# A change to a kernel

A Trainium2 kernel in Tile. Each change is traced through the code before it is run; then its result is given, and at the end why.

## The inputs

From the reference program:

~~~python
D_MODEL = 1024
BATCH = 1
SEQ = 512
DEPTH = 2
CHUNK = 64
N_MIXERS = 2
N_LAYERS_A = (DEPTH + 1) // 2
N_LAYERS_B = DEPTH // 2
A_HEADS = 8
A_HEAD_DIM = 64
A_V_DIM = 2 * A_HEAD_DIM
Q_BLOCK = 128
T5_BUCKETS = 32
T5_MAX_DIST = 1024
B_HEADS = 16
B_HEAD_DIM = D_MODEL // B_HEADS
LEFT_CHUNKS = 8
BAND = (LEFT_CHUNKS + 1) * CHUNK
MAX_REL = 256
N_EXPERTS = 16
N_GROUPS = 4
E_PER_GROUP = N_EXPERTS // N_GROUPS
TOPK_GROUPS = 1
TOP_K = 2
D_FF_EXPERT = 512
NORM_EPS = 1e-6
NEG_INF = -1e30
kernel_name = "hybrid_diffattn_chunkattn_grouped_moe"
_drawn_inputs = setup_inputs
def setup_inputs(seed: int = 0) -> dict:
    key = jax.random.key(seed)
    ks = jax.random.split(key, 24)
    D, F, E = D_MODEL, D_FF_EXPERT, N_EXPERTS
    nrm = lambda k, shape, s: jax.random.normal(k, shape, jnp.float32) * s
    gain = lambda k, shape: 1.0 + 0.02 * jax.random.normal(k, shape, jnp.float32)
    return {
        "x": nrm(ks[0], (BATCH, SEQ, D), 1.0),
        "c": nrm(ks[1], (BATCH, D), 1.0),
        "ada_w": nrm(ks[2], (DEPTH, D, 6 * D), 0.5 * D ** -0.5),
        "ada_b": nrm(ks[3], (DEPTH, 6 * D), 0.01),
        "norm_mix_g": gain(ks[4], (DEPTH, D)),
        "norm_ffn_g": gain(ks[5], (DEPTH, D)),
        "t5_bias": nrm(ks[6], (T5_BUCKETS, A_HEADS), 0.2),
        "a_w_qkv": nrm(ks[7], (N_LAYERS_A, D, 3 * D), D ** -0.5),
        "a_q_gain": gain(ks[8], (N_LAYERS_A, A_HEAD_DIM)),
        "a_k_gain": gain(ks[9], (N_LAYERS_A, A_HEAD_DIM)),
        "a_lambda": nrm(ks[10], (N_LAYERS_A, 4, A_HEAD_DIM), 0.1),
        "a_subln_g": gain(ks[11], (N_LAYERS_A, A_V_DIM)),
        "a_w_o": nrm(ks[12], (N_LAYERS_A, D, D), D ** -0.5),
        "b_w_qkv": nrm(ks[13], (N_LAYERS_B, D, 3 * D), D ** -0.5),
        "b_q_gain": gain(ks[14], (N_LAYERS_B, B_HEAD_DIM)),
        "b_k_gain": gain(ks[15], (N_LAYERS_B, B_HEAD_DIM)),
        "b_rel_bias": nrm(ks[16], (N_LAYERS_B, B_HEADS, 2 * MAX_REL + 1), 0.2),
        "b_w_o": nrm(ks[17], (N_LAYERS_B, D, D), D ** -0.5),
        "router_w": nrm(ks[18], (D, E), D ** -0.5),
        "router_bias": nrm(ks[19], (E,), 0.01),
        "moe_w_gate": nrm(ks[20], (DEPTH, E, D, F), D ** -0.5),
        "moe_w_up": nrm(ks[21], (DEPTH, E, D, F), D ** -0.5),
        "moe_w_down": nrm(ks[22], (DEPTH, E, F, D), F ** -0.5),
    }
def setup_inputs(seed=0):
    import zlib
    import numpy as np
    out = dict(_drawn_inputs(seed))
    spreads = {}
    factors = {'norm_mix_g': 4.612,
     'a_q_gain': 7.605,
     'a_k_gain': 5.93,
     'a_subln_g': 3.519,
     'b_q_gain': 8.0,
     'b_k_gain': 8.0,
     'b_rel_bias': 4.97}
    for name, (base, spread) in spreads.items():
        noise = np.random.default_rng([zlib.crc32(name.encode()), seed]).standard_normal(out[name].shape)
        drawn = base * np.exp(spread * noise) if base else spread * noise
        out[name] = __import__('jax').numpy.asarray(drawn.astype(out[name].dtype))
    for name, factor in factors.items():
        out[name] = (out[name] * factor).astype(out[name].dtype)
    return out
~~~

## The kernel

This version passes the check below. Parts that the changes do not touch are left out, as marked.

~~~python
import math
from contextlib import ExitStack
from itertools import islice
import numpy as np
import concourse.bass as bass
import concourse.tile as tile
from concourse import mybir
from concourse._compat import with_exitstack
F32 = mybir.dt.float32
F32R = mybir.dt.float32r
BF = mybir.dt.bfloat16
F16 = mybir.dt.float16
I32 = mybir.dt.int32
AF = mybir.ActivationFunctionType
OP = mybir.AluOpType
AX = mybir.AxisListType
PSUM = bass.MemoryType.PSUM
DRAM = bass.MemoryType.DRAM
D = 1024
S = 512
NT = S // 128
NE = 16
FF = 512
EPS = 1e-6
# ... lines 25 to 31 stand in the diff
class Ring:
    def __init__(self, nc, pool, tag, bufs):
        self.nc, self.pool, self.tag, self.bufs = nc, pool, tag, bufs
        self.todo, self.ready, self.live = [], [], []
    def add(self, items):
        self.todo.extend(items)
        self.pump()
    def pump(self):
        while len(self.live) < self.bufs and self.todo:
            ap = self.todo[0]
# ... lines 42 to 45 left out
            self.todo.pop(0)
# ... lines 47 to 52 left out
    def take(self):
        return self.ready.pop(0)
    def done(self, t):
        for v in self.live:
            if v[0] is t:
                v[1] = True
        while self.live and self.live[0][1]:
            self.live.pop(0)
        self.pump()
def run_streams(streams):
    live = [[g, float(tot), 0.0] for g, tot in streams]
# ... lines 64 to 78 left out
):
    nc = tc.nc
    V, A, P, G = nc.vector, nc.scalar, nc.tensor, nc.gpsimd
    ctx.enter_context(tc.manual_schedule())
    const = ctx.enter_context(tc.tile_pool(name="const", bufs=1))
    small = ctx.enter_context(tc.tile_pool(name="small", bufs=3))
    dram = ctx.enter_context(tc.tile_pool(name="dram", bufs=1, space=DRAM))
    ringp = ctx.enter_context(tc.tile_pool(name="ring", bufs=1))
    psum = ctx.enter_context(tc.tile_pool(name="psum", bufs=1, space=PSUM))
    def bank(tag, bufs):
        return psum.tile([128, 512], F32, tag=tag, name=tag, bufs=bufs)
    def bc_row(ap, off, n):
        return bass.AP(tensor=ap.tensor, offset=ap.offset + off, ap=[[0, 128], [1, n]])
    def col(ap, off, p, n=1):
        return bass.AP(tensor=ap.tensor, offset=ap.offset + off, ap=[[n, p], [1, n]])
    def flip(b):
        v = b.rearrange("p (t i) -> p t i", i=128)
        return bass.AP(tensor=v.tensor, offset=v.offset + 127, ap=[list(v.ap[0]), list(v.ap[1]), [-1, 128]])
    bg, fin_bg = [], []
    def bg_step(n=1, q=None):
        for _ in range(n):
            v = q if q is not None else fin_bg or bg
            if v:
                v.pop(0)()
    def rsqrt1(s0, s1, out, eng=V):
# ... lines 104 to 121 left out
        G.tensor_scalar(m, src, scale, eps, op0=OP.mult, op1=OP.add)
        G.tensor_scalar(y.bitcast(I32), m.bitcast(I32), -0.5, float(0x5F3759DF), op0=OP.mult, op1=OP.add)
        for _ in range(3):
# ... lines 125 to 129 left out
    def rsqrt(n, src, scale, eps, later=None, out=None):
# ... lines 131 to 148 left out
    xs = const.tile([128, NT, D], F32)
# ... lines 150 to 153 left out
    A.activation(cth, ccol, AF.Exp, scale=-1.0)
    V.tensor_scalar(cth, cth, 1.0, None, op0=OP.add)
    V.reciprocal(cth, cth)
    V.tensor_mul(csil, ccol, cth)
    R_A = 3
    ring = Ring(nc, ringp, "ring", R_A)
    def ada_item(l, g, j):
        return [bass.AP(tensor=ada_w.tensor, offset=ada_w.offset + (l * D + j) * 6 * D + g * 2048,
                        ap=[[8 * 6 * D, 128], [2048, 1], [1, 2048]])]
    def ada_item0(h, i):
        return [bass.AP(tensor=ada_w.tensor, offset=ada_w.offset + j * 6 * D + h * 512,
                        ap=[[8 * 6 * D, 128], [D, 2], [1, 512]]) for j in (2 * i, 2 * i + 1)]
    def qkv_item(w, blk, q):
# ... lines 167 to 174 stand in the diff
    BLOCKS += [("wo", 0, q) for q in range(4)]
    ADA_SEQ = [(0, 1), (0, 2), (1, 0), (1, 1), (1, 2)]
    def w_at(l, n):
        return (1, 0)[l] if 1 <= n <= 11 else 0
    ada_list = [(l, g, j) for l, g in ADA_SEQ for j in range(8)]
    ada_after = ([0, 4, 4, 4, 4, 4, 3, 3, 2, 2, 2, 0, 0, 0, 0, 0], [0, 0, 1, 1, 1, 1, 1, 2, 1, 0, 0, 0, 0, 0, 0, 0])
    ADA_ENG = dict(zip(ADA_SEQ, [(), (0, 1, 3, 4, 6, 7), (0, 2, 4, 6), (0, 3, 6), (0, 1, 3, 4, 6, 7)]))
    def w_item(l, b):
        kind, i, q = b
        if kind == "qkv":
# ... lines 185 to 187 left out
    def mixer_items(l):
        items = []
        for n in range(len(BLOCKS)):
            new = [ada_item(*al.pop(0)) for _ in range(ada_after[l][n])]
# ... lines 192 to 195 left out
    ring.add([ada_item0(0, i) for i in range(4)] + [w_item(0, BLOCKS[0])] + [ada_item0(1, i) for i in range(4)]
             + mixer_items(0))
# ... lines 198 to 204 left out
        for nb in range(2):
            square(t, nb, bank("s", 2))
    jp = const.tile([128, 128], I32)
    G.iota(jp, pattern=[[1, 128]], base=0, channel_multiplier=-1)
    ident = const.tile([128, 128], F32)
    V.tensor_scalar(ident, jp, 0.0, None, op0=OP.is_equal)
    before = const.tile([128, 128], F16)
    V.tensor_scalar(before, jp, 0.0, None, op0=OP.is_gt)
# ... lines 213 to 217 left out
    G.iota(slot1, pattern=[[1, 128]], base=1, channel_multiplier=0,
           allow_small_or_imprecise_dtypes=True)
# ... lines 220 to 229 left out
    G.iota(seq, pattern=[[1, NE]], base=0, channel_multiplier=0, allow_small_or_imprecise_dtypes=True)
# ... lines 231 to 254 left out
    def gains(rws, lamb, lpr):
        V.tensor_copy(rw[:, :, :NE], rws)
        V.scalar_tensor_tensor(gain, qg[:, :, 0:1], 0.125, qg[:, :, 1:2], op0=OP.mult, op1=OP.mult)
        V.tensor_scalar(subg, subg, 1.0 - lambda_init, None, op0=OP.mult)
# ... lines 259 to 261 left out
        A.activation(lam2[:, 2:4], lam2[:, 0:2], AF.Exp)
        V.tensor_sub(nlam, lam2[:, 3:4], lam2[:, 2:3])
        V.tensor_scalar(nlam, nlam, -lambda_init, None, op0=OP.add)
    modd = dram.tile([2, 6 * D], F32, name="modd")
    rowsA = dram.tile([8, RELW], F32, name="rowsA")
    rowsB = dram.tile([16, RELW], F32, name="rowsB")
    wsp = ctx.enter_context(tc.tile_pool(name="wsp", bufs=4))
    def split_half(raw, k, scale=None, eng=V, later=None):
        s = slice(1024 * k, 1024 * k + 1024)
# ... lines 271 to 277 stand in the diff
        else:
            later.append(lambda: eng.tensor_sub(lo, raw[:, s], hi.bitcast(F32)))
        return hi, lo
    mod_ps, adap = {}, []
    mcol = const.tile([128, 2, 4, 8], F32)
    pe_bg = []
    def cols(l, mr, at):
        cb = bank("tr", 2)
        for j in range(4):
            P.transpose(cb[:, 128 * j:128 * j + 128], mr[:, j:512:4], ident)
        for i, h, q in at:
            s = slice(4 * h, 4 * h + 4)
            if i % 2:
                V.scalar_tensor_tensor(mcol[:, l, i, s], cb[:, 32 * q:512:128], 1.0, (gmix if i == 1 else gffn)[:, l, s],
                                       op0=OP.add, op1=OP.mult)
            else:
                V.tensor_copy(mcol[:, l, i, s], cb[:, 32 * q:512:128])
    def ada_start(l, g):
        if 1 not in mod_ps and l:
            b = adap[1].tile([128, NT, 256], F32, tag="g1", name="adab", bufs=1)
            mod_ps[1] = b[:, 0:2, :].rearrange("p a b -> p (a b)")
            G.memset(mod_ps[1], 0.0)
        if 1 not in mod_ps:
            mod_ps[1] = adap[0].tile([128, 512], F32, name="adab")
            mod_ps[2] = adap[0].tile([128, 512], F32, tag="p", name="moda", bufs=4)
            for b in mod_ps.values():
                V.memset(b, 0.0)
# ... lines 305 to 310 stand in the diff
    def ada_first(h, i):
        raw = ring.take()
        t = raw.rearrange("p (j n w) -> p j n w", j=2, n=2)
        if 0 not in mod_ps:
            mod_ps[0] = bank("ada", 1)
        o = [mod_ps[0][64 * h + 32 * n:64 * h + 32 * n + 32, :] for n in range(2)]
        for j in range(2):
            for n in range(2):
                P.matmul(o[n], csil[:, 2 * i + j:2 * i + j + 1].to_broadcast([128, 32]), t[:, j, n, :],
                         start=(i == 0 and j == 0), stop=(i == 3 and j == 1))
            for n in range(2 if i == 3 and j == 0 else 0):
                q = 64 * n + 32 * h
                P.matmul(o[n], ones_f[q:q + 1, :].to_broadcast([1, 32]), mod_ps[1][q:q + 1, :],
                         start=False, stop=False)
        ring.done(raw)
        if i == 3:
            s = slice(64 * h, 64 * h + 64)
# ... lines 328 to 332 left out
    def ada_sum(l, g, v, w, last):
        first = 0 not in mod_ps
        if first:
            mod_ps[0] = bank("ada", 1)
        for n in range(4):
            wn = w[:, 512 * n:512 * n + 512] if v is not ones_f else w[n // 2][:, 512 * (n % 2):512 * (n % 2) + 512]
            P.matmul(mod_ps[0][32 * n:32 * n + 32, :], v.to_broadcast([128, 32]), wn, start=first, stop=last)
        if last:
            ada_end(l, g)
    def ada_next(l, g, j, acc):
        if ada_tot:
            ada_tot.pop()()
        t = ring.take()
        ej = ADA_ENG[l, g]
        if j == 4:
            ada_start(l, g)
        if j not in ej:
            ada_sum(l, g, csil[:, j:j + 1], t, j == 7)
            ring.done(t)
            return
# ... lines 353 to 367 stand in the diff
        ada_tot.append(lambda: ada_sum(l, g, ones_f, acc, j == 7))
    ada_tot = []
    def ada_end(l, g):
# ... lines 371 to 376 stand in the diff
            pe_bg.append(lambda: G.dma_start(
                bass.AP(tensor=modd.tensor, offset=modd.offset + l * 6 * D + g * 2048 + n * 512,
                        ap=[[512, 2], [1, 512]]), mr[32 * n:32 * n + 64:32, :]))
    def keep_busy(n):
        b = bank("s", 2)
        for t in range(n):
            P.matmul(b, ident, xs[:, t % NT, 0:512], start=True, stop=True)
    first_low = []
    def first_parts():
        raw = ring.take()
        parts = [split_half(raw, k, later=first_low) for k in range(2)]
        first_low.append(lambda: ring.done(raw))
        return parts
    def mixer(l, on_half, on_x, before_tail, tail_side, first):
        stk, st = ExitStack(), ExitStack()
        attk = stk.enter_context(tc.tile_pool(name="attk", bufs=1))
        att = st.enter_context(tc.tile_pool(name="att", bufs=1))
# ... lines 394 to 398 left out
        htp = hst.enter_context(tc.tile_pool(name="htp", bufs=1, side="right"))
# ... lines 400 to 410 left out
        while first_low:
            first_low.pop(0)()
        if l == 0:
            v0, v1 = (att.tile([128, NT * 256], F32, tag="v", name="v", bufs=2) for _ in range(2))
            oh, t5s = v0[0:32, 0:RELW], v0[0:32, RELW:RELW + 8]
            ra, rbt = v1[0:8, 0:RELW], v1[32:48, 0:RELW]
            rws = v1[:, RELW:RELW + 8 * NE].rearrange("p (j e) -> p j e", e=NE)
# ... lines 418 to 421 left out
            raw = ring.take()
            first = [split_half(raw, 0, eng=V)]
            cols_first(0)
        state = {}
        def load_split(i):
            raws, parts = [], []
            def piece(k):
# ... lines 429 to 438 stand in the diff
        cur = first
        state["cur"] = load_split(1)
        acc = [bank("mm", 2), bank("mm", 2), bank("s", 2), bank("s", 2)]
        raw0 = att.tile([128, NT, 256], F32, tag="g1", name="raw0", bufs=1)
        def acc_j(j):
            wh, wl = cur[j // 4]
            w = slice(256 * (j % 4), 256 * (j % 4) + 256)
            for t in range(NT):
                for i, (a, b) in enumerate(((hT_hi, wh), (hT_lo, wh), (hT_hi, wl))):
                    P.matmul(acc[t][:, :256], a[:, j, 128 * t:128 * t + 128], b[:, w],
                             start=(j == 0 and i == 0), stop=(j == 7 and i == 2))
        def turn_j(j):
            b = bank("o", 1) if j in (2, 5) else bank("tr", 2)
            for t in range(NT):
                P.transpose(b[:, 128 * t:128 * t + 128], xn[t][:, 512 * (j // 4) + j % 4:512 * (j // 4) + 512:4], ident)
# ... lines 454 to 478 left out
        for v in steps_:
# ... lines 480 to 485 left out
            elif v >= 10:
# ... lines 487 to 489 left out
        for t in range(NT):
            A.activation(raw0[:, t, :], acc[t][:, :256], AF.Copy)
        if l == 0:
            gains(rws, lamb, lpr)
            for o, n in ((0, 512), (512, 128)):
                b = bank("o", 1)
                P.matmul(b[0:8, :n], t5s, oh[:, o:o + n], start=True, stop=True)
                V.tensor_copy(ra[:, o:o + n], b[0:8, :n])
            G.dma_start(rowsA, ra)
            V.tensor_copy(rbt[:, 0:256], rbt[:, 256:257].to_broadcast([16, 256]))
            G.dma_start(rowsB, rbt)
        qkvT = {}
        def o_tiles(q, dt=F32R):
            return [attk.tile([128, 2, S], dt, tag=f"o{h}{q % 3}", name=f"o{h}{q % 3}") for h in range(2)]
        ada_acc = [t.rearrange("p a b -> p (a b)") for t in o_tiles(2, F32)]
        Tt = {}
        oT = {}
        def load_T(p):
            if p > 7:
                return
            n = 1 if l == 0 else 2
            rows = rowsA if l == 0 else rowsB
            for i in range(n):
                t = att.tile([128, 512], F32, tag="T", name="T", bufs=2 + 2 * l)
                G.memset(t[64:128, 448:512], NEG)
                o = rows.offset + (n * p + i) * RELW + 1
                G.dma_start(t[0:64, :], bass.AP(tensor=rows.tensor, offset=o, ap=[[1, 64], [1, 512]]))
                G.dma_start(t[64:128, 0:448], bass.AP(tensor=rows.tensor, offset=o + 64, ap=[[1, 64], [1, 448]]))
                Tt[p, i] = t
        def post_qk(i, q, raw):
            sq = htp.tile([128, NT, 256], F32, tag="big", name="big", bufs=4)
            A.activation(sq, raw, AF.Square)
            ss = small.tile([128, 16], F32, tag="ss", name="ss")
            bg.extend([lambda: None] * 9)
            bg.append(lambda: V.tensor_reduce(ss, sq.rearrange("p t (h d) -> p (t h) d", d=64),
                                              axis=AX.X, op=OP.add))
            r = rsqrt(16, ss, 1.0 / 64, EPS, later=bg)
# ... lines 527 to 545 stand in the diff
            def tick():
                nonlocal n_y
                n_y += 1
                bg_step(3)
                if pe_bg and n_y in (3, 6, 9):
                    pe_bg.pop(0)()
                if side and n_y >= slots_[-len(side)] and n_y in slots_:
                    side.pop(0)()
            if kind == "qkv":
                raw = (att if i == 2 else htp).tile([128, NT, 256], F32, tag="v" if i == 2 else "big", name="raw",
                                                    bufs=2 if i == 2 else 4)
            for t in range(NT):
                ts_ = slice(128 * t, 128 * t + 128)
                if kind == "qkv":
                    ps = bank("mm", 2)
                    k = 0
                    for j in range(8):
                        hi, lo = parts[j // 4]
                        w = slice(256 * (j % 4), 256 * (j % 4) + 256)
                        for a, b in ((hT_hi, hi), (hT_lo, hi), (hT_hi, lo)):
                            P.matmul(ps[:, :256], a[:, j, ts_], b[:, w], start=(k == 0), stop=(k == 23))
                            k += 1
                            if k == 24:
                                A.activation(raw[:, t, :], ps[:, :256], AF.Copy)
                            if k % 8 == 0:
                                tick()
                                yield 870.0
                else:
                    ohi, olo = oT[q]
                    for nb in range(2):
# ... lines 576 to 585 stand in the diff
                            on_half(t, nb, ps)
                            bg_step(5)
                        tick()
                        yield 1300.0
                        if q == 3:
                            on_x(t, nb)
            while side:
                side.pop(0)()
            while pe_bg and kind == "wo":
                pe_bg.pop(0)()
            state["cur"] = nxt
            if kind == "wo":
                if q == 3:
                    on_x(NT, 0)
            elif i == 2:
                qkvT[q, 2] = raw
            else:
                post_qk(i, q, raw)
        def flush_post():
# ... lines 605 to 607 left out
            i, q, raw = state.pop("post")
            tiles = []
            for pr in range(2):
                hi, lo = (att.tile([128, S], F32R, tag=f"{'qk'[i]}T{n}", name=f"{'qk'[i]}T{n}", bufs=3 - i)
# ... lines 612 to 630 left out
        def att_stream(q):
            v = qkvT[q, 2]
            ohi, olo = oT[q] = o_tiles(q)
            ob = {}
            def scores(pr, qt):
# ... lines 636 to 646 left out
                for m in range(2):
                    T = Tt[2 * q + pr, 0 if l == 0 else m]
                    p = att.tile([128, 512], F32, tag="p", name="p", bufs=4)
                    V.tensor_tensor_reduce(out=p[:, :nk], in0=pst[m][:, :nk], in1=T[:, 512 - nk:],
                                           scale=-1.0, scalar=3e38, op0=OP.add, op1=OP.min,
# ... lines 652 to 702 left out
            def finish_a(pr):
# ... lines 704 to 706 left out
                on = att.tile([128, 4, 128], F32, tag="on", name="on", bufs=1)
# ... lines 708 to 714 left out
                for t in range(NT):
                    fin_bg.append(lambda t=t: V.scalar_tensor_tensor(
                        on[:, t, :], on[:, t, :], r4[:, t:t + 1], subg, op0=OP.mult, op1=OP.mult))
                return on
            def parts_o(ohi, olo, pr, b):
                oh_ = ohi[:, pr, :].rearrange("p (t i) -> p t i", i=128)
                A.activation(oh_, flip(b), AF.Copy)
                V.tensor_sub(olo[:, pr, :].rearrange("p (t i) -> p t i", i=128), flip(b), oh_.bitcast(F32))
            def finish_b(ohi, olo, pr, on):
                if on is None:
                    return
                bg_step(len(fin_bg), fin_bg)
                b = bank("tr", 2)
                for t in range(NT):
                    P.transpose(b[:, 128 * t:128 * t + 128], on[:, t, :], ident)
                parts_o(ohi, olo, pr, b)
# ... lines 731 to 737 stand in the diff
                    scored[i - 1] = pr, qt, weigh(pr, qt, pl, st_)
                if fin:
                    wait -= 1
                    if wait == 0:
                        finish_b(*fin)
                        fin = None
                if i - 3 in turned_:
                    pr, qt, pT = turned_.pop(i - 3)
                    values(pr, qt, pT)
                    if qt == NT - 1:
                        fin, wait = (ohi, olo, pr, finish_a(pr)), 3
                if i - 2 in scored:
                    pr, qt, pl = scored.pop(i - 2)
# ... lines 751 to 756 left out
                yield 1.0
            state["fin"] = fin
        def att_cost():
            return 11.0
        idx = {b: n for n, b in enumerate(BLOCKS)}
# ... lines 762 to 781 stand in the diff
            run_streams(streams)
            for _ in main:
                pass
            flush_post()
            if n == 4:
                state["finish_b"](*state.pop("fin"))
            if n == 3:
                hst.close()
                before_tail()
        st.close()
# ... lines 792 to 798 stand in the diff
        return 1 if u and u not in TWO else 0
    def weights_items(l, ids, expert):
        def src(w, v):
            return w[l, v:v + 1] if v < NS else w[l, bass.ds(expert(v), 1)]
        def gu(w, v, h):
            return lambda: (v < NS or "t" in ids) and [src(w, v).rearrange("o (h p j) f -> p (o h) j f", p=128, j=4)[:, h]]
        def dn(v, h):
            return lambda: (v < NS or "t" in ids) and [src(moe_w_down, v).rearrange("o (p h d) f -> p (o h) d f", p=128, h=2)[:, h]]
        it = []
        for u in range(NU + 1):
            up, down = [], []
            if u < NU:
                k = "raw" if u in TWO else "gu"
                up = [(k, gu(w, v, h)) for w in (moe_w_gate, moe_w_up) for h in range(2) for v in UNITS[u]]
            if u:
                down = [("gu" if h < n_split(u - 1) else "dn", dn(v, h)) for h in range(2) for v in UNITS[u - 1]]
# ... lines 815 to 818 left out
    first = None
    for l in range(2):
        tp, mst, rst = (ExitStack() for _ in range(3))
        hs = dram.tile([S, D], F32, name=f"hs{l}")
        xb = dram.tile([S, D], F32, name=f"xb{l}")
        srw = small.tile([128, NE], F32, tag="srw", name="srw", bufs=2)
        rstd = small.tile([128, NT], F32, tag="rstd", name="rstd", bufs=2)
        T = {}
        def before_tail():
            T["ring"] = Ring(nc, mst.enter_context(tc.tile_pool(name="mring", bufs=1, side="right")), "mring", R_M)
            T["ss"] = small.tile([128, NT, 2], F32, tag="ssx", name="ssx")
            ring.add([a for _, a, w in items if w == 0])
            T["ring"].add([a for _, a, w in items if w == 1])
            if l == 0:
                ring.add([w_item(1, BLOCKS[0])] + mixer_items(1))
        split_q, down_q, open_ = [], [], []
        ids, rows_of = {}, {}
        def expert(v):
            if v not in rows_of:
                rows_of[v] = nc.values_load(ids["t"][0:1, v:v + 1], engines=[mybir.EngineType.SP], min_val=0, max_val=NE - 1)
            return rows_of[v]
        items = weights_items(l, ids, expert)
        pieces = list(items)
        def ring_of(w):
            return (ring, T["ring"], T.get("ring2"))[w]
        def pass_on():
            while pieces and pieces[0][0] == "dn":
                r = ring_of(pieces.pop(0)[2])
                down_q.append((r, r.take()))
        def split_next(eng=V, later=None):
            if open_:
                r, raw = open_.pop()
                split_q.append(split_half(raw, 1, eng=eng, later=later))
                if later is None:
                    r.done(raw)
                else:
                    later.append(lambda: r.done(raw))
                return
            pass_on()
            if pieces and pieces[0][0] == "gu":
                r = ring_of(pieces.pop(0)[2])
                raw = r.take()
                split_q.append(split_half(raw, 0, eng=eng, later=later))
                open_.append((r, raw))
        def raw_next():
            pass_on()
            k, _, w = pieces.pop(0)
# ... lines 866 to 868 left out
        def on_start():
            p = T["p"]
            T["rwa"] = p.tile([128, 8, 32], F32, name="rwa")
# ... lines 872 to 876 left out
        def on_half(t, nb, ps):
            A.activation(ps, xs[:, t, 512 * nb:512 * nb + 512], AF.Square, accum_out=T["ss"][:, t, nb:nb + 1])
        def on_cols(t, k):
            if k == 0:
                T["hT"] = T["p"].tile([128, 8, 128], F32, name="hTr", tag="hTr", bufs=1)
# ... lines 882 to 900 left out
        def on_router(t):
# ... lines 902 to 905 left out
            for j in range(8):
                P.matmul(T["lg"][32 * t:32 * t + 32, 0:128], T["rwa"][:, j, :], T["hT"][:, j, :],
                         start=(j == 0), stop=(j == 7))
        def on_x(t, nb):
            if t + nb == 0:
                on_start()
            elif nb:
# ... lines 913 to 915 left out
                T["keep"] = lambda: nc.sync.dma_start(xb[128 * t:128 * t + 128, :], xs[:, t, :])
                if t < NT - 1:
                    T.pop("keep")()
            elif t:
                on_cols(t - 1, 1)
                on_row(t - 1)
            if t == NT:
                on_router(NT - 1)
# ... lines 924 to 930 stand in the diff
        for _ in tail:
            pass
        lgb = bank("tr", 2)
        P.transpose(lgb[:, 0:128], T["lsb"], ident)
        keep_busy(5)
        sc = small.tile([128, NT, NE], F32, tag="sc", name="sc", bufs=1)
        E4 = [128, NT, NE]
        V.tensor_tensor(sc, lgb[:, 0:128].rearrange("p (t e) -> p t e", e=32)[:, :, :NE],
                        rstd[:, :, None].to_broadcast(E4), op=OP.mult)
        V.tensor_tensor(sc, sc, srw[:, None, :].to_broadcast(E4), op=OP.add)
        A.activation(sc, sc, AF.Exp, scale=-1.0)
        bg_step(len(late), late)
        tp.close()
        ast.close()
        rt = mst.enter_context(tc.tile_pool(name="route", bufs=1))
        g2 = rt.tile([128, D], F32, name="g2")
        sst = ExitStack()
        tmp = sst.enter_context(tc.tile_pool(name="tmp", bufs=1))
        V.tensor_scalar(sc, sc, 1.0, None, op0=OP.add)
# ... lines 950 to 982 left out
        V.tensor_scalar(top, rk, 2.0, None, op0=OP.is_lt)
# ... lines 984 to 995 left out
        idx = rt.tile([128, NU], I32, name="idx")
# ... lines 997 to 1019 left out
        def slots(u, i=True, w=True):
# ... lines 1021 to 1051 left out
        def scatter(ix, y, n=128):
            G.indirect_dma_start(out=xb, out_offset=bass.IndirectOffsetOnAxis(ap=ix[0:n], axis=0), in_=y[0:n],
                                 in_offset=None, bounds_check=S - 1, oob_is_err=False, compute_op=OP.add)
        slot_rows(0)
        slots(0, w=False)
        gather(0)
        sst.close()
        mp = mst.enter_context(tc.tile_pool(name="moe", bufs=1))
        b2 = bank("tr", 2)
        for t in range(NT):
            P.matmul(b2[:, 0:NE], ones_b, Mb[:, t, :], start=(t == 0), stop=(t == NT - 1))
        cnt = rt.tile([128, NE], F32, name="cnt")
        key = rt.tile([128, NE], F32, name="key")
        perm = rt.tile([128, NR, NR], F32, name="perm")
        place = rt.tile([128, NR], F32, name="place")
        less = rt.tile([128, NE], F32, name="less")
        flag = rt.tile([1, 1], I32, name="flag")
        gw = rt.tile(E4, F32, name="gw")
        gsum = rt.tile([128, NT], F32, name="gsum")
        def moved(src, n):
            s = mp.tile([128, n, NR, NR], F32, tag="y", name="moved", bufs=2)
            sh = [128, n, NR, NR]
            V.tensor_tensor(s, src[:, :, None, :].to_broadcast(sh), perm[:, None, :, :].to_broadcast(sh), op=OP.mult)
            V.tensor_reduce(src, s, axis=AX.X, op=OP.add)
        def places():
            V.tensor_copy(cnt, b2[:, 0:NE])
            V.scalar_tensor_tensor(key, cnt, -float(NE), seq, op0=OP.mult, op1=OP.add)
            sh = [128, NR, NR]
            k = key[:, NS:]
            V.tensor_tensor(perm, k[:, None, :].to_broadcast(sh), k[:, :, None].to_broadcast(sh), op=OP.is_lt)
            V.tensor_reduce(place, perm, axis=AX.X, op=OP.add)
            V.memset(less[:, 0:NS], 0.0)
            V.tensor_scalar(less[:, NS:], place, NL - 0.5, 64.0, op0=OP.is_gt, op1=OP.mult)
# ... lines 1085 to 1087 left out
        def order_experts():
            sh = [128, NR, NR]
            V.tensor_tensor(perm, seq[:, 0:NR, None].to_broadcast(sh), place[:, None, :].to_broadcast(sh), op=OP.is_equal)
# ... lines 1091 to 1119 left out
        def t_row(b, i, f):
            A.activation(f, b[:, 128 * (i % 4):128 * (i % 4) + 128], AF.Identity,
                         scale=mcol[:, l, 3, i:i + 1], bias=mcol[:, l, 2, i:i + 1])
        def t_parts(src, step=4):
            hi = mp.tile([128, 8, 128], F32R, tag="hgTh", name="hgTh")
            lo = mp.tile([128, 8, 128], F32R, tag="hgTl", name="hgTl")
# ... lines 1126 to 1182 left out
        def act2(t, u, pool):
            V.scalar_tensor_tensor(t, t, 0.5, u, op0=OP.mult, op1=OP.mult)
            return t
        def evac_y(w, banks, y):
            for nb in range(2):
                s = slice(512 * nb, 512 * nb + 512)
                V.scalar_tensor_tensor(y[:, s], banks[nb], w, g2[:, s], op0=OP.mult, op1=OP.mult)
            return y
        def overflow():
            cv = nc.values_load(flag[0:1, 0:1], min_val=-128, max_val=S)
            with tc.If(cv > 0):
                with tc.tile_pool(name="ovf", bufs=1) as op_:
                    gate_weights()
                    pe4 = op_.tile([128, NT], F32, name="pe4")
                    rm = op_.tile([128, 1], F32, name="rm")
                    ax4 = op_.tile([128, NT, 5], BF, name="ax4")
                    ixo = op_.tile([128, 1], I32, name="ixo")
                    wso = op_.tile([128, 1], F32, name="wso")
                    oho = mp.tile([128, NT, 128], BF, tag="heTh", name="oho")
                    hgo = mp.tile([128, D], F32, tag="y", name="hgo", bufs=2)
                    yo = mp.tile([128, D], F32, tag="hgTl", name="yo")
                    hTo = yo.rearrange("p (j i) -> p j i", i=128)
                    wbuf = [mp.tile([128, 512], F32, tag=f"spread{i}", name="wbuf") for i in range(2)]
                    G.memset(hgo, 0.0)
                    with tc.For_i(0, NE, 1) as ev:
                        V.tensor_copy(pe4, posm[:, :, bass.ds(ev, 1)])
                        V.tensor_scalar(rm, less[:, bass.ds(ev, 1)], -128.0, None, op0=OP.add)
                        V.tensor_scalar(pe4, pe4, rm, None, op0=OP.add)
                        V.tensor_copy(ax4, aux[:, :, bass.ds(ev, 1), :])
                        wsrc = [w[l, bass.ds(ev, 1)].rearrange("o (h p j) f -> p (o h) j f", p=128, j=4)
                                for w in (moe_w_gate, moe_w_up, moe_w_down)]
                        def piece(i, j, nb):
                            w = wbuf[(j + nb) % 2]
                            nc.sync.dma_start(w, wsrc[i][:, j // 4, j % 4, 512 * nb:512 * nb + 512])
                            return w
                        with tc.For_i(0, NT, 1):
# ... lines 1219 to 1228 left out
                            gb, ub = bank("mm", 2), bank("s", 2)
                            for i, bb in enumerate((gb, ub)):
                                for j in range(8):
                                    P.matmul(bb, hTo[:, j, :], piece(i, j, 0), start=(j == 0), stop=(j == 7))
                            heo = act2(act1(gb, mp, "hgTf", 1), ub, mp)
                            heTo = t_mid(heo, mp)
                            ob = [bank("o", 1), bank("ada", 1)]
                            for j in range(4):
                                for nb in range(2):
                                    P.matmul(ob[nb], heTo[:, j, :], piece(2, j, nb), start=(j == 0), stop=(j == 3))
                            scatter(ixo, evac_y(wso, ob, yo))
                            V.tensor_scalar(pe4, pe4, -128.0, None, op0=OP.add)
        def load_rows():
            for t in range(NT):
                nc.sync.dma_start(xs[:, t, :], xb[128 * t:128 * t + 128, :])
        TILES = [(t, nb) for nb in range(2) for t in range(NT)]
        ysplit, cb = {}, {}
        def split_y(e, banks):
            y = mp.tile([128, D], F32, tag="y", name="y", bufs=2)
            hi = wsp.tile([128, D], F32R, tag="whi", name="whi")
            lo = wsp.tile([128, D], F32R, tag="wlo", name="wlo")
            for nb in range(2):
                s = slice(512 * nb, 512 * nb + 512)
                V.scalar_tensor_tensor(y[:, s], banks[nb], wsl[:, e:e + 1], g2[:, s], op0=OP.mult, op1=OP.mult)
                A.activation(hi[:, s], y[:, s], AF.Copy)
                V.tensor_sub(lo[:, s], y[:, s], hi[:, s].bitcast(F32))
            ysplit[e] = (hi, lo)
        def combine(e, tiles):
            for c in tiles:
                t, nb = c
                if e == PAIR[0]:
                    n = TILES.index(c) // 2
                    cb[c] = bank(("mm", "s", "tr", "o" if c == TILES[6] else "ada")[n], 2 if n < 3 else 1)
                for k in range(2):
                    P.matmul(cb[c], spread[e][:, t, :], ysplit[e][k][:, 512 * nb:512 * nb + 512],
# ... lines 1264 to 1278 left out
        split_next(later=low)
        split_next(later=low)
# ... lines 1281 to 1283 left out
        slots(1, w=False)
# ... lines 1285 to 1290 left out
        for e in range(NU + 1):
# ... lines 1292 to 1305 left out
            if e:
                f = t_mid(he.pop(e - 1), mp)
                heT[e - 1] = [f]
                if n_split(e - 1):
                    hi, lo = (mp.tile([128, 2, 128], F32R, tag=f"heT{n}", name=f"heT{n}") for n in "hl")
# ... lines 1311 to 1329 left out
            parts = [split_q.pop(0) for _ in range(2 * n_split(e - 1))]
            yb2 = []
            for nb in range(2):
                b = bank("o" if nb == 0 else "ada", 1)
                w = slice(512 * nb, 512 * nb + 512)
                for j, (wh, wl) in enumerate(parts):
                    three(b, hT_[1][:, j, :], hT_[2][:, j, :], wh[:, w], wl[:, w], j == 0, False)
                for j in range(len(parts), 4):
                    c = slice(D * (j % 2) + 512 * nb, D * (j % 2) + 512 * nb + 512)
                    if two:
                        pair(b, hT_[0][:, j, :], [v[:, c] for _, v in raws[2 * (j // 2):2 * (j // 2) + 2]], j == 0, j == 3)
                    else:
                        P.matmul(b, hT_[0][:, j, :], raws[j // 2 - len(raws)][1][:, c], start=(j == 0), stop=(j == 3))
                yb2.append(b)
            for r, wd in raws:
                r.done(wd)
            while len(split_q) < 4 and (open_ or pieces and pieces[0][0] != "raw"):
                split_next()
            next_slots(e)
            if e - 1 in PAIR:
                split_y(e - 1, yb2)
            else:
                y = mp.tile([128, D], F32, tag="y", name="y", bufs=2)
                evac_y(wsl[:, e - 1:e], yb2, y)
                if two:
                    scatter(idx[:, e - 1:e], y, 64)
                    scatter(idx2[:, TWO.index(e - 1):TWO.index(e - 1) + 1], y)
                else:
                    scatter(idx[:, e - 1:e], y)
            if e == NU - 2:
                load_rows()
        combine(PAIR[0], TILES[6:])
        for c in TILES:
            combine(PAIR[1], [c])
            t, nb = c
            s = slice(512 * nb, 512 * nb + 512)
            V.tensor_add(xs[:, t, s], xs[:, t, s], cb.pop(c))
            if l == 0:
                square(t, nb, mp.tile([128, 512], F32, tag="th", name="sq", bufs=2))
            else:
                nc.sync.dma_start(out.rearrange("b (t p) d -> p (b t) d", p=128)[:, t, s], xs[:, t, s])
        first = first_parts() if l == 0 else None
        rst.close()
        mst.close()
def _t5_onehot():
    rel = np.arange(RELW) - S
    nb, mx = 16, 8
# ... lines 1377 to 1386 left out
def kernel(**inputs):
# ... lines 1388 to 1394 left out
    for name in _INS + ["t5_onehot"]:
        a = np.ascontiguousarray(ins[name])
        arrays[f"in_{name}_dram"] = a
        args.append(nc.dram_tensor(f"in_{name}_dram", a.shape, mybir.dt.from_np(a.dtype),
                                   kind="ExternalInput").ap())
    for i, (shape, dtype) in enumerate(_OUTS):
        args.append(nc.dram_tensor(f"out_{i}_dram", shape, mybir.dt.from_np(np.dtype(dtype)),
                                   kind="ExternalOutput").ap())
# ... lines 1403 to 1406 left out
~~~

## The check

Each version is built for the chip and then run in the instruction-level simulator with its race detector on. The run must end, and the outputs must be finite and agree with the reference within bounds. A version can fail by a data race, a semaphore race, a deadlock, NaN or inf, wrong values, a read of memory that it has not written, or a refusal by the build. The simulator fills memory that was never written with NaN and refuses most reads of bytes that still belong to an earlier tile. Tile gives a tile its slot at its first write; tiles of one tag take their slots in the order in which the code first writes them, while other ready work may be reordered; a deadlock over slots is found when the kernel is built.

## Change 1, to the kernel above

~~~diff
--- before.py
+++ after.py
@@ -25,7 +25,7 @@
 NEG = -1e30
 RELW = 640
 NS = 2
-NP = 3
+NP = 4
 NL = NE - NS - 2 * NP
 NR = NE - NS
 OOB = 1024.0
@@ -167,8 +167,8 @@
         return [bass.AP(tensor=w.tensor, offset=w.offset + 512 * h * 3 * D + blk * D + q * 256,
                         ap=[[4 * 3 * D, 128], [3 * D, 4], [1, 256]]) for h in range(2)]
     def wo_item(w, q):
-        return [bass.AP(tensor=w.tensor, offset=w.offset + q * 256 * D,
-                        ap=[[D, 128], [128 * D, 2], [1, D]])]
+        return [bass.AP(tensor=w.tensor, offset=w.offset + q * 256 * D + 512 * nb,
+                        ap=[[D, 128], [128 * D, 2], [1, 512]]) for nb in range(2)]
     BLOCKS = []
     for q in range(4):
         BLOCKS += [("qkv", 0, q), ("qkv", 1, q), ("qkv", 2, q)]
@@ -271,7 +271,8 @@
         hi = wsp.tile([128, 1024], F32R, tag="whi", name="whi")
         lo = wsp.tile([128, 1024], F32R, tag="wlo", name="wlo")
         if scale is not None:
-            G.tensor_mul(raw[:, s], raw[:, s], scale)
+            r3 = raw[:, s].rearrange("p (j f) -> p j f", j=2)
+            V.tensor_mul(r3, r3, scale[:, None, 512 * k:512 * k + 512].to_broadcast([128, 2, 512]))
         A.activation(hi, raw[:, s], AF.Copy)
         if later is None:
             eng.tensor_sub(lo, raw[:, s], hi.bitcast(F32))
@@ -305,6 +306,7 @@
             nc.sync.dma_start(mod_ps[1][0:128:32, :],
                               bass.AP(tensor=ada_b.tensor, offset=ada_b.offset, ap=[[512, 4], [1, 512]]))
             return
+        assert not pe_bg
         G.dma_start(mod_ps[1][0:128:32, :],
                     bass.AP(tensor=ada_b.tensor, offset=ada_b.offset + l * 6 * D + g * 2048,
                             ap=[[512, 4], [1, 512]]))
@@ -353,15 +355,12 @@
         cj = csil[:, j:j + 1]
         for k in range(2):
             w = t[:, 1024 * k:1024 * k + 1024]
-            if k == 0:
-                if j == ej[0]:
-                    V.tensor_scalar(acc[k], w, cj, None, op0=OP.mult)
-                else:
-                    V.scalar_tensor_tensor(acc[k], w, cj, acc[k], op0=OP.mult, op1=OP.add)
+            if j != ej[0]:
+                V.scalar_tensor_tensor(acc[k], w, cj, acc[k], op0=OP.mult, op1=OP.add)
+            elif k:
+                A.activation(acc[k], w, AF.Copy, scale=cj)
             else:
-                A.activation(acc[k] if j == ej[0] else w, w, AF.Copy, scale=cj)
-                if j != ej[0]:
-                    G.tensor_add(acc[k], acc[k], w)
+                V.tensor_scalar(acc[k], w, cj, None, op0=OP.mult)
         ring.done(t)
         if j < ej[-1]:
             return
@@ -371,6 +370,7 @@
         mr = mod_ps[1]
         V.tensor_add(mr, mod_ps.pop(0), mr)
         at = (((1, 2), (0, 0)), ((2, 2),), ((3, 0),))[g]
+        pe_bg.append(lambda: None)
         pe_bg.append(lambda: cols(l, mr, [(i, h, q + h) for i, q in at for h in range(2)]))
         if g:
             n = 2 * g - 2
@@ -429,10 +429,7 @@
                 if k == 0:
                     raws.append(ring.take())
                 raw = raws[0]
-                if BLOCKS[i][0] == "wo":
-                    parts.append(split_half(raw, k, state["g1"], eng=(G if k else V)))
-                else:
-                    parts.append(split_half(raw, k, eng=(V if k else G)))
+                parts.append(split_half(raw, k, state["g1"] if BLOCKS[i][0] == "wo" else None))
                 if k == 1:
                     ring.done(raw)
             return parts, piece
@@ -527,19 +524,64 @@
             v3 = raw.rearrange("p t (h d) -> p (t h) d", d=64)
             bg.append(lambda: V.tensor_mul(v3, v3, r[:, :, None].to_broadcast([128, 16, 64])))
             state["post"] = (i, q, raw)
+        wo_raw, wo_parts = {}, {}
+        def wo_split(q, nb):
+            if nb == 0:
+                wo_raw[q] = ring.take()
+            wo_parts[q, nb] = split_half(wo_raw[q], nb)
+            if nb == 1:
+                ring.done(wo_raw.pop(q))
+        def wo_block():
+            wo_split(2, 0)
+            todo = {3: (0, 1), 8: (1, 1), 10: (2, 1)}
+            nxt = load_split(15)
+            n_y = 0
+            for nb in range(2):
+                ns = slice(512 * nb, 512 * nb + 512)
+                for t2 in range(0, NT, 2):
+                    banks = [bank("mm", 2) for _ in range(2)]
+                    for q in range(3):
+                        hi, lo = wo_parts[q, nb]
+                        ohi, olo = oT[q]
+                        for t, ps in zip((t2, t2 + 1), banks):
+                            ts_ = slice(128 * t, 128 * t + 128)
+                            k = 0
+                            for j in range(2):
+                                w = slice(512 * j, 512 * j + 512)
+                                for a, b in ((ohi, hi), (olo, hi), (ohi, lo)):
+                                    P.matmul(ps, a[:, j, ts_], b[:, w], start=(q == 0 and k == 0), stop=(q == 2 and k == 5))
+                                    k += 1
+                            if q == 2:
+                                V.tensor_mul(ps, ps, state["g1"][:, ns])
+                                V.tensor_add(xs[:, t, ns], xs[:, t, ns], ps)
+                            n_y += 1
+                            bg_step(3)
+                            if pe_bg and n_y % 3 == 0:
+                                pe_bg.pop(0)()
+                            if n_y in todo:
+                                wo_split(*todo[n_y])
+                            if n_y in (14, 22):
+                                nxt[1](n_y // 22)
+                            yield 1300.0
+            state["cur"] = nxt
         def main_block(n):
             kind, i, q = BLOCKS[n]
+            if kind == "wo" and q < 3:
+                yield from wo_block()
+                return
             parts, _ = state["cur"]
-            nxt = load_split(n + 1) if n + 1 < len(BLOCKS) else None
+            nxt = load_split(n + 1) if n + 1 < 12 else None
             adas = [ada_list.pop(0) for _ in range(ada_after[l][n])]
             w_side = [lambda k=k: nxt[1](k) for k in range(2)] if nxt else []
+            if n == 11:
+                w_side = [lambda k=k: wo_split(k, 0) for k in range(2)]
             side = []
             side += [lambda a=a: ada_next(*a, ada_acc) for a in adas]
             o = w_at(l, n)
             side[o:o] = w_side
-            if not nxt:
+            if kind == "wo":
                 side = list(tail_side)
-            slots_ = [1, 3, 5, 7, 9, 11] if kind == "qkv" else [1, 3, 4, 5, 6] if nxt else [1, 3]
+            slots_ = [1, 3, 5, 7, 9, 11] if kind == "qkv" else [1, 3]
             if len(side) > len(slots_):
                 slots_ = [1, 3, 4, 5, 7, 8, 9, 11]
             n_y = 0
@@ -576,10 +618,11 @@
                         ps = bank("mm", 2)
                         k = 0
                         ns = slice(512 * nb, 512 * nb + 512)
+                        hi, lo = parts[nb]
                         for j in range(2):
-                            hi, lo = parts[j]
+                            w = slice(512 * j, 512 * j + 512)
                             for a, b in ((ohi, hi), (olo, hi), (ohi, lo)):
-                                P.matmul(ps, a[:, j, ts_], b[:, ns], start=(k == 0), stop=(k == 5))
+                                P.matmul(ps, a[:, j, ts_], b[:, w], start=(k == 0), stop=(k == 5))
                                 k += 1
                         V.tensor_add(xs[:, t, ns], xs[:, t, ns], ps)
                         if q == 3:
@@ -731,7 +774,7 @@
             state["finish_b"] = finish_b
             steps = [(pr, qt) for pr in range(2) for qt in range(NT)]
             scored, turned_, fin = {}, {}, state.pop("fin", None)
-            wait = 3
+            wait = 3 if q < 3 else 2
             for i in range(len(steps) + 3):
                 if i - 1 in scored:
                     pr, qt, pl, st_ = scored[i - 1]
@@ -762,20 +805,20 @@
         groups = []
         for q in range(4):
             groups.append([idx["qkv", i, q] for i in range(3)])
-        groups.append([idx["wo", 0, q] for q in range(3)])
+        groups.append([idx["wo", 0, 0]])
         load_T(0)
         groups[0] = groups[0][1:]
         post_qk(0, 0, raw0)
         for n, ns in enumerate(groups):
             main = main_stream(ns)
-            held = 3 if l == 0 and n == 4 else 0
-            streams = [(islice(main, 24 - held) if held else main, 4 * 2600.0 * len(ns) * ((1.15 if l else 0.95) if n == 4 else 1.0))]
+            held = 7 if l == 0 and n == 4 else 0
+            streams = [(islice(main, 24 - held) if held else main, 4 * 2600.0 * (3 * (1.15 if l else 0.95) if n == 4 else len(ns)))]
             if 1 <= n <= 4:
                 streams.append((att_stream(n - 1), att_cost()))
             if n == 3:
                 while ada_tot:
                     ada_tot.pop()()
-                while pe_bg:
+                while l and pe_bg:
                     pe_bg.pop(0)()
                 state["g1"] = att.tile([128, D], F32, tag="g1", name="g1", bufs=1)
                 G.dma_start(state["g1"], bc_row(modd, l * 6 * D + 2 * D, D))
@@ -792,7 +835,7 @@
         return stk, main_stream([idx["wo", 0, 3]])
     UNITS = [(v,) for v in range(NS + NL)]
     for i in range(NP):
-        UNITS.insert(NS + 3 * i, (NS + NL + i, NE - 1 - i))
+        UNITS.insert(NS + 2 * i, (NS + NL + i, NE - 1 - i))
     NU = len(UNITS)
     TWO = [u for u in range(NU) if len(UNITS[u]) == 2]
     def n_split(u):
@@ -924,7 +967,7 @@
                 T["lsb"] = T["p"].tile([128, 128], F32, name="lsb")
                 A.activation(T["lsb"], T["lg"][:, 0:128], AF.Copy)
                 late.pop(0)()
-        ast, tail = mixer(l, on_half, on_x, before_tail, 2 * [split_next], first)
+        ast, tail = mixer(l, on_half, on_x, before_tail, 2 * [lambda: split_next(G)], first)
         T["ring2"] = Ring(nc, rst.enter_context(tc.tile_pool(name="mring2", bufs=1, side="right")), "mring2", R_N)
         T["ring2"].add([a for _, a, w in items if w == 2])
         T["p"] = tp.enter_context(tc.tile_pool(name="trans", bufs=1, side="right"))
~~~

### Trace

**Step 1. Hunks.**
- `NP` 3→4: `NL`, `UNITS`, `TWO`.
- `wo_item`: two [128,2,512] pieces, one per column half.
- `split_half`: the scale multiply moves from G to V, with a broadcast.
- `ada_start`: `assert not pe_bg`.
- `ada_next`: first products on V and A, all accumulation on V.
- `ada_end`: one empty `pe_bg` entry.
- `load_split`: one split call, `g1` only for wo.
- New `wo_split`/`wo_block`: tags "whi"/"wlo", ring slots, banks "mm", reads of `oT[0..2]`, updates of `xs`.
- `main_block`: wo q<3 goes to `wo_block`; block 11 does two `wo_split`; new weight indexing for q=3.
- `att_stream`: `wait` starts at 2 for q=3.
- Groups: `held` 3→7, stream cost, `while l and pe_bg`.
- `UNITS` insertion stride 2; tail split on G.

**Step 2. Expert counts.** `NL = 16-2-8 = 6`, so 8 single units. The pairs are (8,15), (9,14), (10,13), (11,12), inserted at 2, 4, 6, 8; `NU` = 12 and all sixteen positions appear once. `less` marks places above 5.5, which are the eight paired experts. An excess past 64 goes to `overflow`. `PAIR` and `next_slots` are left out.

**Step 3. wo layout.** Half k of the raw tile holds columns 512k..512k+511 for j=0,1. `w = slice(512*j, ...)` with `parts[nb]` and `a[:, j, ts_]` pairs row block 128j with its weights. The scale view [128,2,512] uses `scale[:, None, 512k:...]`, the same columns. V reads and writes SBUF in F32, which is legal. The contraction agrees.

**Step 4. Can the new assert fire?** In layer 0, `ada_after` gives 4 items in blocks 1 to 5. Block 2 holds j=4..7 of (0,1) at ticks 1,7,9,11; j=7 is in `ej`, so the sum is deferred to block 3 tick 1. There `ada_end` adds three entries, popped at ticks 3, 6, 9. Block 4 tick 1 (j=4 of (0,2)) finds the list empty. (0,2) ends at block 4 tick 11 and its entries leave in block 5. (1,0) j=4 comes at block 6 tick 3, list empty. (1,0) ends at block 7 tick 3, with two entries leaving at 6 and 9; (1,1) j=4 is at block 9 tick 5. In layer 1, j=4 of (1,2) is in block 6, long after (1,1)'s entries. The assert holds.

**Step 5. `while l and pe_bg`: can g1 be read before it is written?** `modd` offset 2D is written by (0,1)'s entry, popped in block 3. The `g1` DMA is emitted before block 9. The removed flush had nothing to flush in layer 0.

**Step 6. "whi"/"wlo" with 4 slots.** Block 11 holds two parts and adds (0,0), (1,0). `wo_split(2,0)` and, at `n_y`=3, (0,1) take block 11's slots. (1,1) at `n_y`=8 takes (0,0)'s slot, last read in yields 7 and 8. (2,1) at 10 takes (1,0)'s, last read in 9 and 10. The wo3 halves at 14 and 22 take (2,0)'s, last read at 12, and (0,1)'s, last read at 20. Each reuse follows the last read.

Ring: wo0, wo1, wo2 occupy three slots and are done at 3, 8, 10; wo3 is taken at 14. That holds too.

**Step 7. Is `oT[2]` complete when `wo_block` reads it?** In layer 0 its pr=1 part is written by the `finish_b` carried in `fin`, now at i=1 of `att_stream(3)`. `wo_block` yields in the order nb, t2, q, t: q=0 at 1-2, q=1 at 3-4, q=2 at 5-6. The selection code of `run_streams` is left out. If it advances the stream with the smallest fraction, main gains 1300/29640 = 0.044 per yield and the attention stream 1/11 = 0.091; i=1 is emitted about when main has done three yields, before the fifth. That fits, and it explains the change from 3 to 2.

**Step 8. What happens to `oT[0]` when `oT[3]` is written?** `o_tiles` uses `tag=f"o{h}{q % 3}"` from `attk`, `bufs=1`. So `oT[3]` and `oT[0]` share one slot per h, "o00" and "o10". The old order finished q=0 in the first 8 of 24 yields. The new one reads `oT[0]` in four rounds: yields 1-2, 7-8, 13-14 and 19-20.

When is `oT[3]` first written? In `att_stream(3)`, step index 3 is (pr 0, qt 3). Its `values` run at i=6, where `fin, wait = (...), 3` is set after that iteration's decrement. Decrements at i=7, 8, 9 bring `finish_b` at i=9. In layer 0 `parts_o` then writes `ohi` with `A.activation(oh_, flip(b), AF.Copy)` and `olo` with `V.tensor_sub`. The stream's last i is 10, so both writes are emitted inside the stream.

**Step 9. Where is main at that point?** For l=0 and n=4, `held = 7` and `islice(main, 24 - held)` gives 17 yields. Only after `run_streams` ends does `for _ in main: pass` emit yields 18 to 24. Yields 19 and 20 are `P.matmul(ps, a[:, j, ts_], ...)` with `ohi, olo = oT[0]`. They come after the write of `oT[3]`, however `run_streams` picks, since the attention stream must be exhausted first.

**Step 10. Does anything break the cycle?** `oT[3]` needs the slot that `oT[0]` gives up only after all its readers, yields 19 and 20 included. Those matmuls use two "mm" banks. With two slots, the banks of round 4 wait for round 3's `V.tensor_mul`/`V.tensor_add`. Round 3's q=2 yields are 17 and 18; yield 18 is held, so its V operations are emitted after the blocked `V.tensor_sub` of `parts_o`. V is a strict FIFO queue by the Trainium skill's TensorE page, and the kernel enters `tc.manual_schedule()`, so traced order is kept. V waits for the `oT[0]` slot, the slot waits for P, and P waits for a bank that V must empty. Had ready work been free to move past the blocked writes, the matmuls could in principle run first; that is the only escape, and manual order speaks against it.

**Step 11. Layer 1, for comparison.** There main gains 1300/35880 = 0.036 per yield, and `oT[3]` is first written by `finish_a` at i=6, which starts at 0.545, after about 16 yields. Yields 19 and 20 are still to be emitted. The fault is not confined to layer 0, which comes first.

**Step 12. Remaining places.** `split_next(G)` subtracts SBUF from SBUF on G, which is legal. `A.activation(acc[k], w, AF.Copy, scale=cj)` uses a [128,1] scale. `V.tensor_mul(ps, ps, g1)` has one PSUM input. `state["cur"] = nxt` hands wo3's two halves to block 15.

**Step 13. Weighing.** Layout, assert, weight slots and `oT[2]` order hold. The reuse of the single "o00"/"o10" slots by `oT[3]` while yields 19 and 20 still have to read `oT[0]` is a slot cycle in layer 0, independent of the unseen stream picker. The forecast is a deadlock over slots, found when the kernel is built.

Verdict before the run: it deadlocks (chance of passing: 13 in 100).

### Result

The version deadlocked.

~~~text
DeadlockException: Deadlock detected!
Tile ring_3707 (needed by I-3708, InstDMACopy from kernel.py::50) is waiting for a slot of tag 'ring' (without tag= or offset=, a tile's tag is its name) of pool 'ring' (bufs=3); all of that tag's slots are held by ring_3281, ring_3399, ring_3444.
Tile o00_3237 (needed by I-3628, InstActivation from kernel.py::764) is waiting for a slot of tag 'o00' (without tag= or offset=, a tile's tag is its name) of pool 'attk' (bufs=1); all of that tag's slots are held by o00_893.
If the tiles on a line above must be live at the same time, raise bufs= for their tag or give some of them another tag.
  line 1446, in kernel: with _tile.TileContext(nc) as tc:
~~~

## Trying a fix

Steps 8 to 10 of the trace found this fault: `o00_3237` is `oT[3]`, first written by I-3628 in `parts_o`, and `o00_893` is `oT[0]`, still read at yields 19 and 20. The wait of `ring_3707` likely only follows. A repair must read `oT[0]` earlier; no extra SBUF is then needed.

~~~diff
--- before.py
+++ after.py
@@ -534,12 +534,12 @@
         def wo_block():
             wo_split(2, 0)
-            todo = {3: (0, 1), 8: (1, 1), 10: (2, 1)}
+            todo = {3: (0, 1), 12: (1, 1), 14: (2, 1)}
             nxt = load_split(15)
             n_y = 0
-            for nb in range(2):
+            for nb, t2s, qs in ((0, (0,), (0, 1, 2)), (1, (0, 2), (0,)), (0, (2,), (0, 1, 2)), (1, (0, 2), (1, 2))):
                 ns = slice(512 * nb, 512 * nb + 512)
-                for t2 in range(0, NT, 2):
+                for t2 in t2s:
                     banks = [bank("mm", 2) for _ in range(2)]
-                    for q in range(3):
+                    for q in qs:
                         hi, lo = wo_parts[q, nb]
                         ohi, olo = oT[q]
@@ -550,7 +550,7 @@
                                 w = slice(512 * j, 512 * j + 512)
                                 for a, b in ((ohi, hi), (olo, hi), (ohi, lo)):
-                                    P.matmul(ps, a[:, j, ts_], b[:, w], start=(q == 0 and k == 0), stop=(q == 2 and k == 5))
+                                    P.matmul(ps, a[:, j, ts_], b[:, w], start=(q == qs[0] and k == 0), stop=(q == qs[-1] and k == 5))
                                     k += 1
-                            if q == 2:
+                            if q == qs[-1]:
                                 V.tensor_mul(ps, ps, state["g1"][:, ns])
                                 V.tensor_add(xs[:, t, ns], xs[:, t, ns], ps)
@@ -561,5 +561,5 @@
                             if n_y in todo:
                                 wo_split(*todo[n_y])
-                            if n_y in (14, 22):
+                            if n_y in (16, 22):
                                 nxt[1](n_y // 22)
                             yield 1300.0
~~~

The last read of `oT[0]` falls at yield 12 of 24, inside the 17 that layer 0 emits beside the attention. The `oT[2]` reads stay at 5 and 6. Weight slots free at 10, 12, 14 and 16, so splits at 12, 14, 16 and 22 follow the reads. Four extra evacuations change only the order of addition. Risks are the unseen stream picker and a second fault hidden in the eight-expert pairing, its SBUF total or its routing. Chance of passing: 72 in 100.

The patched version passed the check.

The run confirms that the cycle is gone; the patched version was not run on a chip. The patch cures the fault for the check: `oT[0]` is really read for the last time at yield 12. It gives up single evacuation for the second column half, which adds four, and splits weights later. The extra evacuations do not change only the order of addition: each partial sum is now multiplied by `g1` on its own, so rounding changes too. "must read `oT[0]` earlier" is too strong: a slot of its own for `oT[3]` would also break the cycle, at a cost in SBUF.

## Why change 1 failed

The rule, from the code and the message: a slot takes a new tile only after the last reader of the old one, so a reader of the old tile emitted after the new tile's first write deadlocks where it cannot be moved ahead of that write.

Before the change the same `q % 3` tag was safe, because the wo blocks ran one q at a time: `oT[0]` was finished by yield 8 of 24, and `att_stream(3)` first writes `oT[3]` in layer 0 only in the `finish_b` at i=9, about yield 19, and in layer 1 in `finish_a` at i=6, about yield 16, if `run_streams` picks as step 7 supposes. In layer 0 the stream's first `finish_b` is the one carried in `fin`, which writes `oT[2]`.

On a chip. The build stops while the instructions are being ordered, so no program exists and nothing reaches a chip.

The trace in hindsight. The forecast was right; steps 8 and 9 decided it.

Step 4 is false in two places. "j=7 is in `ej`, so the sum is deferred to block 3 tick 1": `ADA_ENG` gives (0,1) the empty tuple, so its sum runs at block 2 tick 11. "(0,2) ends at block 4 tick 11": its j=7 is in `ej`, so `ada_end` runs at block 5 tick 1. The assert still holds.

Steps 7 and 11 rest on a guess at the left-out `run_streams`; step 9 does not. The result settles step 10's doubt that the matmuls might run first. Its wait of P for a bank is not confirmed, since the message lists no `mm` tile. The message does list a `ring` wait, likely a consequence of the `o00` one: it was gone in the patched version, which releases wo1 and wo2 from the ring later than before.

To carry over. When a change spreads the reads of one tile over a longer loop, find the tile that next takes its slot and compare that tile's first write with the last read as emitted, counting iterations held back until another stream ends.
